# A change to a kernel

A Trainium2 kernel in Tile. Each change is traced through the code before it is run; then its result is given, and at the end why.

## The inputs

From the reference program:

~~~python
D_MODEL = 1024
BATCH = 1
SEQ = 256
DEPTH = 2
N_MIXERS = 2
Q_BLOCK = 128
ROPE_THETA = 10000.0
NORM_EPS = 1e-6
DIFF_HEAD_DIM = 64
DIFF_HEADS = D_MODEL // (2 * DIFF_HEAD_DIM)
DIFF_QK_WIDTH = DIFF_HEADS * 2 * DIFF_HEAD_DIM
DIFF_V_DIM = 2 * DIFF_HEAD_DIM
DIFF_V_WIDTH = DIFF_HEADS * DIFF_V_DIM
MLA_NOPE = 128
MLA_ROPE = 64
MLA_QK_DIM = MLA_NOPE + MLA_ROPE
MLA_V = 128
MLA_HEADS = D_MODEL // MLA_V
MLA_Q_LORA = 3 * D_MODEL // 8
MLA_KV_LORA = D_MODEL // 4
MLA_A_WIDTH = MLA_Q_LORA + MLA_KV_LORA + MLA_ROPE
N_GROUPS = 8
EXPERTS_PER_GROUP = 8
N_EXPERTS = N_GROUPS * EXPERTS_PER_GROUP
TOP_K = 2
EXPERT_FF = D_MODEL // 4
DEPTH_2 = 1
HEAD_DIM = 64
N_HEADS_SWA = D_MODEL // (2 * HEAD_DIM)
N_KV_SWA = max(1, N_HEADS_SWA // 4)
N_HEADS_FOX = D_MODEL // (2 * HEAD_DIM)
WINDOW = 128
BLOCK = 128
D_FF = ((8 * D_MODEL // 3 + 127) // 128) * 128
CONV_WIDTH = 3
EPS = 1e-6
NEG = -1e30
Q_A = N_HEADS_SWA * HEAD_DIM
KV_A = N_KV_SWA * HEAD_DIM
F_B = N_HEADS_FOX
def setup_inputs(seed=0):
    out = dict(first_inputs(seed))
    for name, value in second_inputs(seed + 1).items():
        if name != "x":
            out[name + "_2"] = value
    return out
def setup_inputs(seed=0):
    import zlib
    import numpy as np
    out = dict(_drawn_inputs(seed))
    spreads = {}
    factors = {'diff_lambda_k2': 4.106,
     'mla_q_a_norm': 5.603,
     'mla_kv_a_norm': 2.992,
     'mla_q_norm': 7.694,
     'mla_k_norm': 5.313,
     'moe_b_group': 3.882,
     'moe_b_expert': 3.93,
     'b_ada_2': 3.371,
     'g_attn_2': 7.717,
     'b_f_2': 3.42,
     'sinks_2': 170.309,
     'g_mlp_2': 4.803,
     'conv_b_2': 8.0}
    for name, (base, spread) in spreads.items():
        noise = np.random.default_rng([zlib.crc32(name.encode()), seed]).standard_normal(out[name].shape)
        drawn = base * np.exp(spread * noise) if base else spread * noise
        out[name] = __import__('jax').numpy.asarray(drawn.astype(out[name].dtype))
    for name, factor in factors.items():
        out[name] = (out[name] * factor).astype(out[name].dtype)
    return out
~~~

## The kernel

This version passes the check below. Parts that the changes do not touch are left out, as marked.

~~~python
import math
from contextlib import ExitStack
import concourse.bass as bass
import concourse.tile as tile
from concourse import mybir
from concourse.bass import ds, ts
from concourse._compat import with_exitstack
F32 = mybir.dt.float32
F32R = mybir.dt.float32r
I32 = mybir.dt.int32
AF = mybir.ActivationFunctionType
ALU = mybir.AluOpType
AX = mybir.AxisListType
ET = mybir.EngineType
PSUM = bass.MemoryType.PSUM
P = 128
T = 2
D = 1024
KD = 8
EPS = 1e-6
NEG = -1e30
BIG = 1000.0
CAP = 32
REGIONS = 16
FF2 = 2816
NFF = 22
D_IN = 2312
C_ID, C_MASK, C_ROPE, C_US, C_UI, C_IOTA, C_DIST, C_N = 0, 128, 512, 768, 896, 1024, 1064, 1448
ROWS = (("attn_norm", 16), ("ffn_norm", 16), ("g_attn_2", 8), ("g_mlp_2", 8), ("c_2", 8), ("diff_subln", 1),
        ("mla_q_a_norm", 3), ("mla_kv_a_norm", 2), ("mla_q_nope", 1), ("mla_k_nope", 1))
BCS = (("lq1", 64), ("lk1", 64), ("lq2", 64), ("lk2", 64), ("dq", 64), ("dk", 64), ("mq", 64), ("mk", 64),
       ("rb0", 72), ("rb1", 72), ("bf", 8), ("sinks", 8))
def offsets(table):
    o, n = {}, 0
    for name, k in table:
        o[name] = n
        n += k
    return o, n
VR, NROWS = offsets(ROWS)
BC, NBC = offsets(BCS)
def dram(ap, offset, dims):
    return bass.AP(tensor=ap.tensor, offset=ap.offset + offset, ap=dims)
def view(t, shape):
    v = t[:, :math.prod(shape)]
    if len(shape) == 2:
        v = v.rearrange("p (a b) -> p a b", a=shape[0])
    elif len(shape) == 3:
        v = v.rearrange("p (a b c) -> p a b c", a=shape[0], b=shape[1])
    elif len(shape) == 4:
        v = v.rearrange("p (a b c d) -> p a b c d", a=shape[0], b=shape[1], c=shape[2])
    return v
class Regions:
    def __init__(self, nc, pool, plan):
        self.nc, self.pool, self.plan = nc, pool, plan
        self.free = list(range(REGIONS))
        self.keep = 0
        self.spare, self.turn = [], 0
        self.loaded = 0
        self.tiles = {}
    def _tile(self, i, dt):
        return self.pool.tile([P, 2048], dt, tag=f"R{i}", name=f"R{i}")
    def take(self, shape, dt=F32):
        i = self.free.pop(0)
        self.keep = max(0, self.keep - 1)
        return view(self._tile(i, dt), shape), i
    def give(self, *ids):
        self.free.extend(ids)
        self.fill()
    def pieces(self, n):
        if n:
            self.spare = [self.free.pop(0) for _ in range(n)]
            self.turn = n + 1
            self.keep = max(0, self.keep - n)
        else:
            ids, self.spare = self.spare, []
            self.give(*ids)
    def pair(self):
        n = len(self.spare)
        self.turn = (self.turn + 1) % (n + 2)
        return self._tile(self.spare[self.turn], F32R) if self.turn < n else None
    def want(self, n):
        self.keep = n
        self.fill()
    def fill(self):
        while self.loaded < len(self.plan) and len(self.free) > self.keep:
            key, shape, src = self.plan[self.loaded]
            i = self.free.pop(0)
            v = view(self._tile(i, F32), shape)
            if len(src) == 1:
                self.nc.sync.dma_start(v, src[0])
            else:
                for sub, s in src:
                    self.nc.sync.dma_start(v[sub], s)
            self.tiles[key] = (v, i)
            self.loaded += 1
    def get(self, key):
        return self.tiles[key][0]
    def done(self, *keys):
        for key in keys:
            self.free.append(self.tiles.pop(key)[1])
        self.fill()
def ada_pieces(part):
    if part < 2:
        return [(("ada", part, k), k, 1, 2048 * part, 2048) for k in range(8)]
    return [(("ada", part, k), k, 2, 1024 * part, 1024) for k in range(0, 8, 2)]
def ada_plan(a, add, parts):
    for s in parts:
        for key, k, nk, c0, n in ada_pieces(s):
            add(key, (nk, n), dram(a["w_ada_2"], k * P * 6144 + c0, [[6144, P], [P * 6144, nk], [1, n]]))
            yield
    while True:
        yield
def moe_plan(a, add, i):
    E1 = 1024 * 256
    every = slice(None)
    add(("wr", i), (8, 72),
        ((every, every, slice(0, 8)), dram(a["moe_w_group"], i * D * 8, [[8, P], [1024, 8], [1, 8]])),
        ((every, every, slice(8, 72)), dram(a["moe_w_expert"], i * D * 64, [[64, P], [8192, 8], [1, 64]])))
    def down(g):
        base = (i * 64 + 4 * g) * E1
        for c in range(4):
            h, k = divmod(c, 2)
            add(("moe", i, g, "d", c), (4, 512),
                dram(a["moe_w_down"], base + k * 1024 + h * 512, [[2048, P], [E1, 4], [1, 512]]))
    for g in range(16):
        base = (i * 64 + 4 * g) * E1
        if g == 15:
            down(14)
        for c in range(4):
            for nm, w in (("g", a["moe_w_gate"]), ("u", a["moe_w_up"])):
                add(("moe", i, g, nm, c), (4, 512), dram(w, base + c * 512, [[2048, P], [E1, 4], [1, 512]]))
            if c == 1 and 0 < g < 15:
                down(g - 1)
    down(15)
def make_plan(a, stop):
    plan = []
    def add(key, shape, *src):
        plan.append((key, shape, src))
    def rows(name, w, ncol, k0, nk, c0, nc_):
        add(name, (nk, nc_), dram(w, k0 * P * ncol + c0, [[ncol, P], [P * ncol, nk], [1, nc_]]))
    for hf in range(2):
        for nm, base in (("q", 0), ("k", 1024), ("v", 2048)):
            for kh in range(2):
                rows(("diff", nm, hf, kh), a["diff_w_in"], 3072, 4 * kh, 4, base + 512 * hf, 512)
    ada = ada_plan(a, add, (0,))
    for _ in range(8):
        next(ada)
    for kh in range(4):
        rows(("diff_out", kh), a["diff_w_out"], 1024, 2 * kh, 2, 0, 1024)
    moe_plan(a, add, 0)
    for j, c0, n in ((1, 384, 320), (0, 0, 384)):
        for kh in range(2):
            rows(("mla_a", j, kh), a["mla_w_a"], 704, 4 * kh, 4, c0, n)
    for i in range(2):
        rows(("kvb", i), a["mla_w_kvb"], 2048, 0, 2, 1024 * i, 1024)
        for j in range(2):
            rows(("qb", 2 * i + j), a["mla_w_qb"], 1536, 0, 3, 384 * (2 * i + j), 384)
    for kh in range(4):
        rows(("mla_out", kh), a["mla_w_out"], 1024, 2 * kh, 2, 0, 1024)
    moe_plan(a, add, 1)
    w = a["w_in_2"]
    every = slice(None)
    ada = ada_plan(a, add, (1, 4))
    for kh in range(2):
        add(("mix", "kv", kh), (4, 264),
            ((every, every, slice(0, 256)),
             dram(w, 4 * kh * P * D_IN + 512, [[D_IN, P], [P * D_IN, 4], [1, 256]])),
            ((every, every, slice(256, 264)),
             dram(w, 4 * kh * P * D_IN + 2304, [[D_IN, P], [P * D_IN, 4], [1, 8]])))
    for nm, base in (("qa", 0), ("qb", 768), ("kb", 1280), ("vb", 1792)):
        for kh in range(2):
            rows(("mix", nm, kh), w, D_IN, 4 * kh, 4, base, 512)
            next(ada)
            next(ada)
    for kh in range(4):
        rows(("mix_out", kh), a["w_out_2"], 1024, 2 * kh, 2, 0, 1024)
    ada = ada_plan(a, add, (5,))
    for _ in range(4):
        next(ada)
    for i in range(11):
        rows(("up", 0, i), a["w_up_2"], 2 * FF2, 0, 8, 256 * i, 256)
        rows(("up", 1, i), a["w_up_2"], 2 * FF2, 0, 8, FF2 + 256 * i, 256)
        rows(("down", i), a["w_down_2"], 1024, 2 * i, 2, 0, 1024)
    ends = {1: ("diff_out", 3), 2: ("moe", 0, 15, "d", 3), 3: ("mla_out", 3), 4: ("moe", 1, 15, "d", 3),
            5: ("mix_out", 3)}
    if stop in ends:
        last = [i for i, pl in enumerate(plan) if pl[0] == ends[stop]][0]
        plan = plan[:last + 1]
    return plan
def staged(n, *stages):
    for step in range(n + len(stages) - 1):
        for s in reversed(range(len(stages))):
            if stages[s] is not None and 0 <= step - s < n:
                stages[s](step - s)
@with_exitstack
def tile_model(ctx: ExitStack, tc: tile.TileContext, a: dict, out: bass.AP, stop: int = 6):
    nc = tc.nc
    V, S, G, PE = nc.vector, nc.scalar, nc.gpsimd, nc.tensor
    cp = ctx.enter_context(tc.tile_pool(name="cp", bufs=1))
    sp = ctx.enter_context(tc.tile_pool(name="sp", bufs=1))
    rp = ctx.enter_context(tc.tile_pool(name="rp", bufs=1))
    pp = ctx.enter_context(tc.tile_pool(name="pp", bufs=1, space=PSUM))
    ctx.enter_context(tc.manual_schedule(engines={ET.SP}))
    def sb(shape, tag, bufs=1, dt=F32):
        return sp.tile(shape, dt, tag=tag, name=tag, bufs=bufs)
    def t2(shape):
        return view(sp.tile([P, 512], F32, tag="t2", name="t2", bufs=5), shape)
    def t15():
        return sp.tile([P, 384], F32, tag="t15", name="t15", bufs=8)
    def t1(shape, dt=F32):
        return view(sp.tile([P, 256], dt, tag="t1", name="t1", bufs=9), shape)
    def t4(shape, dt=F32):
        return view(sp.tile([P, 1024], dt, tag="t4", name="t4", bufs=4), shape)
    def phase(*shapes):
        room, o, out = sp.tile([P, 1152], F32, tag="phase", name="phase", bufs=1), 0, []
        for shape in shapes:
            out.append(view(room[:, o:], shape))
            o += math.prod(shape)
        assert o <= 1152
        return out
    def junk(shape):
        return view(sp.tile([P, 512], F32, tag="junk", name="junk", bufs=1), shape)
    def mm_ps():
        return pp.tile([P, 512], F32, tag="mm", name="mm", bufs=3)
    def ad_ps():
        return pp.tile([P, 512], F32, tag="ad", name="ad", bufs=1)
    turn = [0]
    def acc_ps(four):
        turn[0] = (turn[0] + 1) % 4
        return ad_ps() if four and turn[0] == 0 else mm_ps()
    def token_accs():
        return [[mm_ps(), mm_ps()], [mm_ps(), ad_ps()]]
    def sc_ps():
        return pp.tile([P, 512], F32, tag="sc", name="sc", bufs=2)
    def at_ps():
        return pp.tile([P, 512], F32, tag="at", name="at", bufs=2)
    x = cp.tile([P, T, D], F32, tag="x", name="x")
    for t in range(T):
        nc.sync.dma_start(x[:, t, :], dram(a["x"], t * P * D, [[D, P], [1, D]]))
    con = cp.tile([P, C_N], F32, tag="con", name="con")
# ... lines 241 to 243 left out
    bcs = cp.tile([P, NBC], F32, tag="bcs", name="bcs")
    ffng = cp.tile([P, 2, 8], F32, tag="ffng", name="ffng")
    reg = Regions(nc, rp, make_plan(a, stop))
# ... lines 247 to 259 left out
    def bc(name, n):
        return bcs[:, BC[name]:BC[name] + n]
    one = cp.tile([P, 1], F32, tag="one", name="one")
    V.memset(one, 1.0)
    ones = one.to_broadcast([P, P])
    def exp_log():
        S.preload_act_table_set("natural_log_exp_and_others")
# ... lines 267 to 269 left out
    vT = cp.tile([P, NROWS], F32, tag="vT", name="vT")
    V.tensor_copy(vT, pt[:, :NROWS])
    def vcol(nm, n, off=0):
        return vT[:, VR[nm] + off:VR[nm] + off + n]
    def rsqrt(y, u):
        shp = list(y.shape)
        a1 = sp.tile(shp, F32, tag="rs_a", name="rs_a", bufs=4)
        S.activation(a1, u, AF.Ln)
        S.activation(y, a1, AF.Exp, scale=-0.5)
        a2 = sp.tile(shp, F32, tag="rs_b", name="rs_b", bufs=4)
        V.tensor_tensor(a2, y, y, op=ALU.mult)
        V.scalar_tensor_tensor(a2, a2, -0.5, u, op0=ALU.mult, op1=ALU.mult)
        V.scalar_tensor_tensor(y, a2, 1.5, y, op0=ALU.add, op1=ALU.mult)
    def row_norm():
        ss = sb([P, T], "ms_ss", 2)
        S.activation(t4((D,)), x[:, 0, :], AF.Square, accum_out=ss[:, 0:1])
        V.tensor_tensor_reduce(out=t4((D,)), in0=x[:, 1, :], in1=x[:, 1, :], scale=1.0, scalar=0.0,
                               op0=ALU.mult, op1=ALU.add, accum_out=ss[:, 1:2])
        u = sb([P, T], "ms_u", 2)
        V.tensor_scalar(u, ss, 1.0 / D, EPS, op0=ALU.mult, op1=ALU.add)
        rs = sb([P, T], "rs", 2)
        rsqrt(rs, u)
        return u, rs
    fence = []
    def behind_fence():
        order = ExitStack()
        for ins in fence:
            order.enter_context(tc.issue_after(ins))
        return order
    def row_inverse(t):
        s = sb([P, 2], "ri_s", 2)
        for hf in range(2):
            S.activation(junk((512,)), x[:, t, ts(hf, 512)], AF.Square, accum_out=s[:, hf:hf + 1])
        u = sb([P, 1], "ri_u", 2)
        V.tensor_scalar(u, s[:, 0:1], 1.0 / D, EPS, op0=ALU.mult, op1=ALU.add)
        V.scalar_tensor_tensor(u, s[:, 1:2], 1.0 / D, u, op0=ALU.mult, op1=ALU.add)
        r = sb([P, 1], "ri_r", 2)
        rsqrt(r, u)
        return r
    def split(w):
        shape = tuple(w.shape[1:])
        room = reg.pair()
        if room is None:
            hi, lo = t4(shape, F32R), t4(shape, F32R)
        else:
            hi, lo = view(room[:, 0:1024], shape), view(room[:, 1024:2048], shape)
        with behind_fence():
            S.activation(hi, w, AF.Copy)
            V.tensor_tensor(lo, w, hi.bitcast(F32), op=ALU.subtract)
        return hi, lo
    def split_to(hi, lo, src, scale=None):
        if scale is None:
            first = S.activation(hi, src, AF.Copy)
            V.tensor_tensor(lo, src, hi.bitcast(F32), op=ALU.subtract)
        else:
            first = S.activation(hi, src, AF.Copy, scale=scale)
            V.scalar_tensor_tensor(lo, src, scale, hi.bitcast(F32), op0=ALU.mult, op1=ALU.subtract)
        return first.ins
    def mm3(acc, lt, rt, start, stop, **kw):
        PE.matmul(acc, lhsT=lt[0], rhs=rt[0], start=start, stop=False, **kw)
        PE.matmul(acc, lhsT=lt[0], rhs=rt[1], start=False, stop=False, **kw)
        PE.matmul(acc, lhsT=lt[1], rhs=rt[0], start=False, stop=stop, **kw)
    cs = cp.tile([P, 8], F32, tag="cs", name="cs")
# ... lines 333 to 337 left out
    modT = cp.tile([P, 6, 8], F32, tag="modT", name="modT")
    garow = cp.tile([P, 512], F32, tag="garow", name="garow")
    class Ada:
        def __init__(self, *parts, room=ad_ps):
            self.todo = [(s, pc) for s in parts for pc in ada_pieces(s)]
            self.room = room
# ... lines 344 to 377 left out
    def gate_row(vec):
        m = 512 if vec == 2 else 256
        halves = []
        for hf in range(2):
# ... lines 382 to 389 left out
        return halves
    def transposed(src, evac):
        for kp in range(4):
            pt = sc_ps() if kp % 2 else at_ps()
            for k2 in range(2):
                for t in range(T):
                    tr = PE.transpose(pt[:, 256 * k2 + 128 * t:256 * k2 + 128 * t + 128], src(t, 2 * kp + k2), ident)
            for k2 in range(2):
                evac(2 * kp + k2, pt[:, ts(k2, 256)])
        return tr.ins
    def gained_hT(src, gain, shift=None):
        hi, r0 = reg.take((KD, 256), F32R)
        lo, r1 = reg.take((KD, 256), F32R)
        def ev(k, ps):
            if shift is None:
                split_to(hi[:, k, :], lo[:, k, :], ps, gain[:, k:k + 1])
            else:
                m = t1((256,))
                V.tensor_scalar(m, ps, gain[:, k:k + 1], shift[:, k:k + 1], op0=ALU.mult, op1=ALU.add)
                split_to(hi[:, k, :], lo[:, k, :], m)
        return (hi, lo), (r0, r1), transposed(src, ev)
# ... lines 411 to 414 left out
        for key, n in wkeys:
# ... lines 416 to 448 left out
    def add_to_x(accs, gate=None):
        for t in range(T):
            for hf in range(2):
                xs = x[:, t, ts(hf, 512)]
                if gate is None:
                    V.tensor_tensor(xs, xs, accs[t][hf], op=ALU.add)
                else:
                    tmp = t2((512,))
                    V.tensor_tensor(tmp, accs[t][hf], gate[hf], op=ALU.mult)
                    V.tensor_tensor(xs, xs, tmp, op=ALU.add)
    def rope_tables(rt, gq, gk):
        for i, nm in enumerate((gq, gk)):
            g = bc(nm, 64)
            for t in range(T):
                G.tensor_tensor(rt[:, i, t, 0, :], ropec[:, t, 0, :], g, op=ALU.mult)
                G.tensor_tensor(rt[:, i, t, 1, 0:32], ropec[:, t, 1, 0:32], g[:, 32:64], op=ALU.mult)
                G.tensor_tensor(rt[:, i, t, 1, 32:64], ropec[:, t, 1, 32:64], g[:, 0:32], op=ALU.mult)
    def rope(dst, src, rt, i, t, n):
        ta = t2((n, 64))
        tb = t2((n, 64))
        V.tensor_tensor(ta, src, rt[:, i, t, 0:1, :].to_broadcast([P, n, 64]), op=ALU.mult)
        for hf in range(2):
            V.tensor_tensor(tb[:, :, 32 * hf:32 * hf + 32], src[:, :, 32 - 32 * hf:64 - 32 * hf],
                            rt[:, i, t, 1:2, 32 * hf:32 * hf + 32].to_broadcast([P, n, 32]), op=ALU.mult)
        G.tensor_tensor(dst, ta, tb, op=ALU.add)
    def softmax_scores(ps, dst, m0, m1, maxes):
        V.tensor_tensor_reduce(out=dst[:, 0:128], in0=ps[:, 0:128], in1=m0, scale=1.0, scalar=-3.0e38,
                               op0=ALU.add, op1=ALU.max, accum_out=maxes[0])
        V.tensor_tensor_reduce(out=dst[:, 128:384], in0=ps[:, 128:384], in1=m1, scale=1.0, scalar=-3.0e38,
                               op0=ALU.add, op1=ALU.max, accum_out=maxes[1])
    QT = ((0, slice(0, 128)), (1, slice(128, 384)))
    def probsT(pc):
        pt = at_ps()
        for b in range(3):
            PE.transpose(pt[:, ts(b, P)], pc[:, ts(b, P)], ident)
        pT = t15()
        S.activation(pT, pt[:, 0:384], AF.Copy)
        return pT
# ... lines 487 to 510 left out
    cT = cp.tile([P, 4, 44], F32, tag="cT", name="cT")
    def conv_columns():
        cw = t1((2, P))[0:88]
        G.dma_start(cw, a["p_conv"])
        pt = at_ps()
        for j in range(2):
            PE.transpose(pt[:, 88 * j:88 * j + 88], cw[:, j, :], ident[0:88, 0:88])
        S.activation(cT, pt[:, 0:176].rearrange("p (a b) -> p a b", a=4), AF.Copy)
    lam_init = 0.8 - 0.6 * math.exp(-0.3 * 0)
    def diff_attention():
        reg.pieces(2)
        hT, hr, _ = gained_hT(lambda t, k: x[:, t, ts(k, P)], vcol("attn_norm", 8))
# ... lines 523 to 527 left out
        def factors():
            lt = t1((2, 64))
            ls = sb([P, 2], "ls")
            nlam = sb([P, 1], "nlam")
            V.tensor_tensor(lt[:, 0, :], bc("lq1", 64), bc("lk1", 64), op=ALU.mult)
            V.tensor_tensor(lt[:, 1, :], bc("lq2", 64), bc("lk2", 64), op=ALU.mult)
            V.tensor_reduce(ls, lt, axis=AX.X, op=ALU.add)
            S.activation(ls, ls, AF.Exp)
            V.scalar_tensor_tensor(nlam, ls[:, 1:2], -lam_init, ls[:, 0:1], op0=ALU.add, op1=ALU.subtract)
            sub8 = sb([P, 1], "sub8")
            V.tensor_scalar(sub8, vcol("diff_subln", 1), 1.0 - lam_init, None, op0=ALU.mult)
            return nlam, sub8
        nlam, sub8 = factors()
        vreg, rv = reg.take((2, T, 512))
        held = [rv]
        oT = None
        state = {}
        for hf in range(2):
# ... lines 546 to 548 left out
            for n_, nm in enumerate("qk"):
                dst = qkreg[:, n_].rearrange("p t (g d) -> p t g d", g=8)
                sums = sb([P, T, 8], "sums" + nm, 2)
                def ev(t, ps, n_=n_, dst=dst, sums=sums):
                    pv = ps.rearrange("p (g d) -> p g d", g=8)
                    sq = t2((8, 64))
                    S.activation(sq, pv, AF.Square)
                    V.tensor_reduce(sums[:, t, :], sq, axis=AX.X, op=ALU.add)
                    rope(dst[:, t], pv, rt, n_, t, 8)
# ... lines 558 to 572 left out
            def evv(t, ps, v=v):
                S.activation(v[:, t, :], ps, AF.Copy, scale=rs[:, t:t + 1])
# ... lines 575 to 593 left out
                nm_ = sb([P, T, 2], "nm", 3)
# ... lines 595 to 634 left out
            def stage_c(hh, hf=hf):
                o, ro = state[hh]
                for t in range(T):
                    V.tensor_scalar(o[:, t, :], o[:, t, :], ro[:, t:t + 1], None, op0=ALU.mult)
                pt = at_ps()
                for t in range(T):
                    PE.transpose(pt[:, ts(t, P)], o[:, t, :], ident)
                h = 4 * hf + hh
                split_to(oT[0][:, h, :], oT[1][:, h, :], pt[:, 0:256], sub8)
# ... lines 644 to 650 left out
    def moe(i, held):
# ... lines 652 to 654 left out
        def ev(k, ps):
            dst = xT[k // 4][:, k % 4, :]
            if k % 2:
                S.activation(dst, ps, AF.Copy)
            else:
                V.tensor_copy(dst, ps)
# ... lines 661 to 670 left out
        lg, em, sel, rk, wf = phase((T, 72), (T, 8, 8), (T, 64), (T, 64), (T, 64))
# ... lines 672 to 682 left out
        def b8(z):
            return z.to_broadcast([P, T, 8])
        def first_max(src, tag):
            mx = sb([P, T, 1], tag + "mx")
            V.tensor_reduce(mx, src, axis=AX.X, op=ALU.max)
            eq = sb([P, T, 8], tag + "eq")
            V.tensor_tensor(eq, src, b8(mx), op=ALU.is_equal)
            V.scalar_tensor_tensor(eq, eq, -100.0, io8b, op0=ALU.mult, op1=ALU.add)
            mi = sb([P, T, 1], tag + "mi")
            V.tensor_reduce(mi, eq, axis=AX.X, op=ALU.min)
            oh = sb([P, T, 8], tag + "oh")
            V.tensor_tensor(oh, eq, b8(mi), op=ALU.is_equal)
            return mx, oh
# ... lines 696 to 716 left out
        PE.matmul(pc[:, 0:64], lhsT=ones, rhs=sel[:, 1, :], start=False, stop=True)
        V.scalar_tensor_tensor(rk, sel, -BIG, pk[:, 0:128].rearrange("p (t e) -> p t e", t=2),
                               op0=ALU.mult, op1=ALU.add)
        def combine():
            ge = sb([P, T, 8], "ge")
            V.tensor_tensor(ge, gl, b8(gmx), op=ALU.subtract)
            S.activation(ge, ge, AF.Exp)
            gs = sb([P, T, 1], "gs")
            V.tensor_reduce(gs, ge, axis=AX.X, op=ALU.add)
            ed = sb([P, T, 1], "ed")
            V.tensor_tensor(ed, m2, m1, op=ALU.subtract)
            S.activation(ed, ed, AF.Exp)
            w1 = sb([P, T, 1], "w1")
            V.scalar_tensor_tensor(w1, ed, 1.0, gs, op0=ALU.add, op1=ALU.mult)
            V.reciprocal(w1, w1)
            w2 = sb([P, T, 1], "w2")
            V.tensor_tensor(w2, ed, w1, op=ALU.mult)
            ow = sb([P, T, 8], "ow")
            V.tensor_tensor(ow, o1, b8(w1), op=ALU.mult)
            ow2 = sb([P, T, 8], "ow2")
            V.tensor_tensor(ow2, o2, b8(w2), op=ALU.mult)
            V.tensor_tensor(ow, ow, ow2, op=ALU.add)
            for t in range(T):
                V.tensor_tensor(wf[:, t].rearrange("p (g e) -> p g e", g=8),
                                goh[:, t, :, None].to_broadcast([P, 8, 8]),
                                ow[:, t, None, :].to_broadcast([P, 8, 8]), op=ALU.mult)
            cmx = sb([1, 16], "cmx")
            V.tensor_reduce(cmx, pc[0:1, 0:64].rearrange("p (g e) -> p g e", g=16), axis=AX.X, op=ALU.max)
            cnt = sb([1, 16], "cnt", 1, I32)
            V.tensor_copy(cnt, cmx)
            return cnt
        sl4 = iota[:, 0:32][:, None, :].to_broadcast([P, 4, 32])
        reg.done(("wr", i))
        ovx = [t2((4, P)) for _ in range(2)]
        ovy = [sp.tile([P, 512], F32R, tag="t2", name="t2", bufs=5) for _ in range(2)]
# ... lines 752 to 755 left out
        r2 = sb([P, T, 4], "r2")
        def one_hot(rks, ov=False):
            gm = view(ov4[0], (T, 4, 32)) if ov else t1((T, 4, 32))
            for t in range(T):
                V.tensor_tensor(gm[:, t], sl4, rks[:, t, :, None].to_broadcast([P, 4, 32]), op=ALU.is_equal)
            return gm
        def gather_half(gm, xg, hb):
            pg = sc_ps()
            for k4 in range(4):
                for t in range(T):
                    PE.matmul(pg[:, ts(k4, P)], lhsT=h[:, t, 4 * hb + k4, :], rhs=gm[:, t].rearrange("p a b -> p (a b)"),
                              start=(t == 0), stop=(t == 1))
            V.tensor_tensor(xg[hb], pg.rearrange("p (k n) -> p k n", k=4),
                            gain[:, 4 * hb:4 * hb + 4, None].to_broadcast([P, 4, P]), op=ALU.mult)
        def slots():
            xg = t4((KD, P))
            return [xg[:, 0:4, :], xg[:, 4:8, :]]
        def gather(rks, ov=False):
            gm = one_hot(rks, ov)
            xg = ovx if ov else slots()
            for hb in range(2):
                gather_half(gm, xg, hb)
            return gm, xg
        def scatter_matrix(g, gm, ov=False):
            gw = view(ov4[1], (T, 4, 32)) if ov else t1((T, 4, 32))
            for t in range(T):
                V.tensor_tensor(gw[:, t], gm[:, t], wf[:, t, 4 * g:4 * g + 4, None].to_broadcast([P, 4, 32]),
                                op=ALU.mult)
            ptr = at_ps()
            for t in range(T):
                PE.transpose(ptr[:, ts(t, P)], gm[:, t].rearrange("p a b -> p (a b)"), ident)
            for t in range(T):
                PE.matmul(ptr[:, 256:257], lhsT=gw[:, t].rearrange("p a b -> p (a b)"), rhs=one,
                          start=(t == 0), stop=(t == 1))
            sc = ovs if ov else t1((256,), F32R)
            S.activation(sc, ptr[:, 0:256], AF.Copy)
            ws = ovw1 if ov else sb([P, 1], "ws", 2)
            V.tensor_copy(ws, ptr[:, 256:257])
            return sc, ws
        def gate_up_chunk(g, pgu, xg, c):
            for nm, co in (("g", 0), ("u", 256)):
                w = reg.get(("moe", i, g, nm, c))
                for kk in range(2):
                    for j in range(4):
                        gate_up_mm(pgu, xg, 2 * c + kk, j, co, w[:, j, ts(kk, 256)])
        def gate_up(g, xg, ov=False):
            pgu = ad_ps()
            for c in range(4):
                gate_up_chunk(g, pgu, xg, c)
            return hidden_T(hidden(pgu, ov), ov)
        def gate_up_mm(pgu, xg, k, j, co, w):
            PE.matmul(pgu[32 * j:32 * j + 32, co:co + 256], lhsT=xg[k // 4][:, k % 4, 32 * j:32 * j + 32], rhs=w,
                      start=(k == 0 and co == 0), stop=(k == 7), skip_group_check=True)
        def hidden(pgu, ov=False):
            hid = ov4[3][:, 0:256] if ov else t1((256,))
            S.activation(hid, pgu[:, 0:256], AF.Silu)
            hd = ov4[0][:, 0:256] if ov else t1((256,))
            V.tensor_tensor(hd, hid, pgu[:, 256:512], op=ALU.mult)
            return hd
        def hidden_T(hd, ov=False):
            pt = at_ps()
            for k in range(2):
                PE.transpose(pt[:, ts(k, P)], hd.rearrange("p (q k) -> p k q", k=2)[:, k, :], ident)
            hT2 = view(ov4[1], (2, P)) if ov else t1((2, P))
            V.tensor_copy(hT2, pt[:, 0:256].rearrange("p (k n) -> p k n", k=2))
            return hT2
        def down_mm(g, hT2):
            pys = []
            for hf in range(2):
                py = mm_ps()
                for k in range(2):
                    w = reg.get(("moe", i, g, "d", 2 * hf + k))
                    for j in range(4):
                        PE.matmul(py[32 * j:32 * j + 32, :], lhsT=hT2[:, k, 32 * j:32 * j + 32], rhs=w[:, j, :],
                                  start=(k == 0), stop=(k == 1))
                pys.append(py)
            return pys
        def weighted(pys, hf, ws, ov=False, tables=False):
            if ov:
                y = ovy
            else:
                room = t4((2, 512), F32R)
                y = [room[:, 0, :], room[:, 1, :]]
            ins = split_to(y[0], y[1], pys[hf], ws)
            if tables:
                with tc.issue_after(ins):
                    exp_log()
            return y
        def scatter(hf, sc, y):
            pos = [mm_ps() for _ in range(T)]
            for part in range(2):
                for t in range(T):
                    PE.matmul(pos[t], lhsT=sc[:, ts(t, P)], rhs=y[part], start=(part == 0), stop=(part == 1))
            for t in range(T):
                xs = x[:, t, ts(hf, 512)]
                V.tensor_tensor(xs, xs, pos[t], op=ALU.add)
        def down_more(g, hT2, sc):
            pys = down_mm(g, hT2)
            for hf in range(2):
                scatter(hf, sc[0], weighted(pys, hf, sc[1], True))
        def more_rounds(g):
            V.tensor_scalar(r2, r2, float(CAP), None, op0=ALU.subtract)
            gm, xg = gather(r2, True)
            sc = scatter_matrix(g, gm, True)
            pgu = ad_ps()
            for c in range(4):
                for w, co in ((a["moe_w_gate"], 0), (a["moe_w_up"], 256)):
                    for j in range(4):
                        G.dma_start(ovw, dram(w, (i * 64 + 4 * g + j) * 1024 * 256 + c * 512, [[2048, P], [1, 512]]))
                        for kk in range(2):
                            gate_up_mm(pgu, xg, 2 * c + kk, j, co, ovw[:, ts(kk, 256)])
            down_more(g, hidden_T(hidden(pgu, True), True), sc)
        def rounds(g, n, first):
            with tc.If(n > first * CAP):
                with tc.For_i(0, (n - first * CAP + CAP - 1) // CAP, 1):
                    more_rounds(g)
        def further(g):
            V.tensor_scalar(r2, rk[:, :, 4 * g:4 * g + 4], float(CAP), None, op0=ALU.subtract)
            gm_o, xg_o = gather(r2, True)
            return xg_o, scatter_matrix(g, gm_o, True)
        def beyond(g, n, more):
            with tc.If(n > CAP):
                if g:
                    down_more(g, *more)
                    rounds(g, n, 2)
                else:
                    V.tensor_copy(r2, rk[:, :, 0:4])
                    rounds(0, n, 1)
        gm, xg = one_hot(rk[:, :, 0:4]), slots()
        pgu = ad_ps()
        for c in range(4):
            if c % 2 == 0:
                gather_half(gm, xg, c // 2)
            gate_up_chunk(0, pgu, xg, c)
            reg.done(*[("moe", i, 0, nm, c) for nm in "gu"])
        cnt = combine()
        last = None
        for g in range(15):
            n = nc.values_load(cnt[0:1, g:g + 1], min_val=0, max_val=256)
            if g:
                pgu = ad_ps()
                for c in range(2):
                    gate_up_chunk(g, pgu, xg, c)
                n_, hT2, sc, more = last
                pys = down_mm(g - 1, hT2)
                ys = [weighted(pys, hf, sc[1]) for hf in range(2)]
                for c in range(2, 4):
                    gate_up_chunk(g, pgu, xg, c)
            hd = hidden(pgu)
            if g:
                for hf in range(2):
                    scatter(hf, sc[0], ys[hf])
                beyond(g - 1, n_, more)
                reg.done(*[("moe", i, g - 1, "d", c) for c in range(4)])
            more = None
            if g:
                with tc.If(n > CAP):
                    xg_o, sc_o = further(g)
                    pgu = ad_ps()
                    for c in range(4):
                        gate_up_chunk(g, pgu, xg_o, c)
                    more = (hidden_T(hidden(pgu, True), True), sc_o)
                reg.done(*[("moe", i, g, nm, c) for c in range(4) for nm in "gu"])
            sc = scatter_matrix(g, gm)
            gm, xg = one_hot(rk[:, :, 4 * g + 4:4 * g + 8]), slots()
            gather_half(gm, xg, 0)
            hT2 = hidden_T(hd)
            gather_half(gm, xg, 1)
            last = (n, hT2, sc, more)
        reg.want(8)
        with tc.manual_schedule(engines={ET.PE}):
            n = nc.values_load(cnt[0:1, 15:16], min_val=0, max_val=256)
            n_, hT2, sc, more = last
            pys = down_mm(14, hT2)
            for hf in range(2):
                scatter(hf, sc[0], weighted(pys, hf, sc[1]))
            beyond(14, n_, more)
            reg.done(*[("moe", i, 14, "d", c) for c in range(4)])
            pgu, pgu_o = ad_ps(), mm_ps()
            for c in range(2):
                gate_up_chunk(15, pgu, xg, c)
            with tc.If(n > CAP):
                xg_o, sc_o = further(15)
                for c in range(2):
                    gate_up_chunk(15, pgu_o, xg_o, c)
            for c in range(2, 4):
                gate_up_chunk(15, pgu, xg, c)
            hd = hidden(pgu)
            sc = scatter_matrix(15, gm)
            hT2 = hidden_T(hd)
            with tc.If(n > CAP):
                for c in range(2, 4):
                    gate_up_chunk(15, pgu_o, xg_o, c)
                more = (hidden_T(hidden(pgu_o, True), True), sc_o)
            reg.done(*[("moe", i, 15, nm, c) for c in range(4) for nm in "gu"])
            beyond(15, n, more)
            pys = down_mm(15, hT2)
            for hf in range(2):
                scatter(hf, sc[0], weighted(pys, hf, sc[1], tables=hf == 0))
        reg.want((7, 9)[i])
        reg.done(*[("moe", i, 15, "d", c) for c in range(4)])
        reg.give(rh)
    def mla():
        reg.pieces(2)
        hT, hr, _ = gained_hT(lambda t, k: x[:, t, ts(k, P)], vcol("attn_norm", 8, 8))
        aa, raa = reg.take((T, 704))
        aT0, ra0 = reg.take((KD, 256), F32R)
        aT1, ra1 = reg.take((KD, 256), F32R)
        aT = (aT0, aT1)
        sa = sb([P, T, 3], "sa")
        ga = vcol("mla_q_a_norm", 5)
        def columns(j, c0, n, width):
            def ev(t, ps):
                S.activation(junk((n,)), ps[:, 0:n], AF.Square, accum_out=sa[:, t, j:j + 1])
                V.tensor_copy(aa[:, t, c0:c0 + width], ps)
            gemm_tok(hT, [(("mla_a", j, kh), 4) for kh in range(2)], width, ev)
        def normed(j, c0, n):
            ua = sb([P, T], "ua", 2)
            V.scalar_tensor_tensor(ua, sa[:, :, j], 1.0 / n, epsp, op0=ALU.mult, op1=ALU.add)
            ra = sb([P, T], "ra", 2)
            rsqrt(ra, ua)
            S.activation(aa[:, 0, c0:c0 + n], aa[:, 0, c0:c0 + n], AF.Copy, scale=ra[:, 0:1])
            V.tensor_scalar(aa[:, 1, c0:c0 + n], aa[:, 1, c0:c0 + n], ra[:, 1:2], None, op0=ALU.mult)
            for k in range(c0 // P, (c0 + n) // P):
                pt = at_ps()
                for t in range(T):
                    PE.transpose(pt[:, ts(t, P)], aa[:, t, ts(k, P)], ident)
                split_to(aT0[:, k, :], aT1[:, k, :], pt[:, 0:256], ga[:, k:k + 1])
# ... lines 984 to 990 left out
        columns(0, 0, 384, 384)
        reg.want(6)
        reg.give(*hr)
        normed(0, 0, 384)
# ... lines 995 to 1002 left out
        held = []
        oT = None
        state = {}
        for i in range(2):
# ... lines 1007 to 1014 left out
            ks = sb([P, T, 4], "ks", 2)
            w = reg.get(("kvb", i))
            for c in range(2):
                ws = split(w[:, :, ts(c, 512)])
                for t in range(T):
                    ps = acc_ps(True)
                    for k in range(2):
                        mm3(ps, [z[:, 3 + k, ts(t, P)] for z in aT], [z[:, k, :] for z in ws], k == 0, k == 1)
                    hh = 2 * c
                    pv = ps.rearrange("p (h s d) -> p h s d", h=2, s=2)
# ... lines 1025 to 1027 left out
                    S.activation(vv[:, t, hh:hh + 2, :], pv[:, :, 1, :], AF.Copy)
            reg.done(("kvb", i))
            uk = sb([P, T, 4], "uk", 2)
            V.tensor_tensor(uk, ks, sa[:, :, 2:3].to_broadcast([P, T, 4]), op=ALU.add)
# ... lines 1032 to 1039 left out
            for j2 in range(2):
                w = reg.get(("qb", 2 * i + j2))
                accs = [acc_ps(True) for _ in range(T)]
                for b, m in ((0, 2), (2, 1)):
                    ws = split(w[:, b:b + m, :])
                    for kk in range(m):
                        for t in range(T):
                            mm3(accs[t][:, 0:384], [z[:, b + kk, ts(t, P)] for z in aT], [z[:, kk, :] for z in ws],
                                b + kk == 0, b + kk == 2)
                for t in range(T):
# ... lines 1050 to 1093 left out
            def stage_b(h, vv=vv, i=i):
                pT = probsT(state[h])
                po = at_ps()
                PE.matmul(po[:, 0:256], lhsT=vv[:, 0, h, :], rhs=pT[:, 0:256], start=True, stop=False,
                          skip_group_check=True)
                PE.matmul(po[:, 128:256], lhsT=vv[:, 1, h, :], rhs=pT[:, 256:384], start=False, stop=True,
                          skip_group_check=True)
                split_to(oT[0][:, 4 * i + h, :], oT[1][:, 4 * i + h, :], po[:, 0:256])
# ... lines 1102 to 1121 left out
    def mixer():
# ... lines 1123 to 1130 left out
        def evkv(t, ps):
            for r in range(2):
                V.tensor_copy(kd[:, t, :, :].rearrange("p (v r) d -> p v r d", r=2)[:, :, r, :],
                              ps[:, 0:128].rearrange("p (v d) -> p v d", v=2))
            S.activation(va[:, t].rearrange("p a b -> p (a b)"), ps[:, 128:256], AF.Copy)
            V.tensor_tensor(fl[:, t, :], ps[:, 256:264], bc("bf", 8), op=ALU.add)
        gemm_tok(hT, [(("mix", "kv", kh), 4) for kh in range(2)], 264, evkv)
        def ev_to(dst):
            def f(t, ps):
                (S.activation(dst[:, t, :], ps, AF.Copy) if t else V.tensor_copy(dst[:, t, :], ps))
            return f
# ... lines 1142 to 1163 left out
        state = {}
        def pair_T(src):
            pt = at_ps()
            for t in range(T):
                PE.transpose(pt[:, ts(t, P)], src(t), ident)
            dst = t1((256,))
            V.tensor_copy(dst, pt[:, 0:256])
            return dst
        def av(po, c, v0, v1, pT):
            rs_ = slice(64 * c, 64 * c + 64)
            PE.matmul(po[rs_, 0:256], lhsT=v0, rhs=pT[:, 0:256], start=True, stop=False, skip_group_check=True)
            PE.matmul(po[rs_, 128:256], lhsT=v1, rhs=pT[:, 256:384], start=False, stop=True, skip_group_check=True)
# ... lines 1176 to 1191 left out
        def swa_b(h):
            hp, c = divmod(h, 2)
            if c == 0:
                state["po"] = at_ps()
            pT = probsT(state[h])
            av(state["po"], c, va[:, 0, hp // 2, :], va[:, 1, hp // 2, :], pT)
            if c == 1:
                split_to(oT[0][:, hp, :], oT[1][:, hp, :], state["po"][:, 0:256])
# ... lines 1200 to 1213 left out
        def fox_b(h):
            hp, c = divmod(h, 2)
            if c == 0:
                state["po"] = at_ps()
            pT = probsT(state[h])
            av(state["po"], c, vb[:, 0, ts(h, 64)], vb[:, 1, ts(h, 64)], pT)
            if c == 1:
                split_to(oT[0][:, 4 + hp, :], oT[1][:, 4 + hp, :], state["po"][:, 0:256])
        staged(8, swa_a, None, swa_b)
        for nm, dst in (("qb", qb), ("kb", kb), ("vb", vb)):
# ... lines 1224 to 1230 left out
    def mlp(held):
# ... lines 1232 to 1238 left out
        def up(j):
# ... lines 1240 to 1263 left out
            state[j] = hs
        def down(j):
            i, j2 = divmod(j, 2)
            if j == NFF - 2:
                state["gate"] = gate_row(5)
            hs = state.pop(j)
            ws = split(reg.get(("down", i))[:, j2, :])
            for t in range(T):
                for hf in range(2):
                    mm3(accs[t][hf], [z[:, ts(t, P)] for z in hs], [z[:, ts(hf, 512)] for z in ws],
                        j == 0, j == NFF - 1)
            if j2 == 1:
                reg.done(("up", 0, i), ("up", 1, i), ("down", i))
# ... lines 1277 to 1294 left out
    held = diff_attention()
# ... lines 1296 to 1298 left out
        held = mla()
# ... lines 1300 to 1302 left out
        held = mixer()
# ... lines 1304 to 1308 left out
_WEIGHTS = ['x', 'diff_w_in', 'diff_w_out', 'mla_w_a', 'mla_w_qb', 'mla_w_kvb', 'mla_w_out', 'moe_w_group',
# ... lines 1310 to 1352 left out
def kernel(**inputs):
# ... lines 1354 to 1360 left out
    for name, a in _arrays(inputs).items():
        arrays[f"in_{name}_dram"] = a
        args[name] = nc.dram_tensor(f"in_{name}_dram", a.shape, _mybir.dt.from_np(a.dtype),
                                    kind="ExternalInput").ap()
    out = nc.dram_tensor("out_0_dram", (1, 256, 1024), _mybir.dt.float32, kind="ExternalOutput").ap()
# ... lines 1366 to 1370 left out
~~~

## The check

Each version is built for the chip and then run in the instruction-level simulator with its race detector on. The run must end, and the outputs must be finite and agree with the reference within bounds. A version can fail by a data race, a semaphore race, a deadlock, NaN or inf, wrong values, a read of memory that it has not written, or a refusal by the build. The simulator fills memory that was never written with NaN and refuses most reads of bytes that still belong to an earlier tile. Tile gives a tile its slot at its first write; tiles of one tag take their slots in the order in which the code first writes them, while other ready work may be reordered; a deadlock over slots is found when the kernel is built. The race detector takes semaphore waits and drains, with what follows from them, as order. Queue order serves between TensorE's matmuls and transposes, except in the row-tile case below; on another engine it does not order a compute instruction's write after an earlier compute instruction's read, whatever the distance. It also counts as data races, when nothing orders them, two engines on one PSUM bank and 32-partition quadrant, reads included; two matmuls from different row tiles of one tiling mode into one bank and quadrant; and two Pool instructions in which different Q7 cores both read or both write the same 16 partitions, the cores being counted from each operand's start partition. A wait on an engine's compute instruction covers its earlier compute instructions. Most reads of SBUF or PSUM bytes last written under another tensor's name are refused, padding included.

## Change 1, to the kernel above

~~~diff
--- before.py
+++ after.py
@@ -85,9 +85,10 @@
         while self.loaded < len(self.plan) and len(self.free) > self.keep:
             key, shape, src = self.plan[self.loaded]
             i = self.free.pop(0)
-            v = view(self._tile(i, F32), shape)
+            whole = self._tile(i, F32)
+            v = view(whole, shape)
             if len(src) == 1:
-                self.nc.sync.dma_start(v, src[0])
+                self.nc.sync.dma_start(whole if key[0] == "moe" else v, src[0])
             else:
                 for sub, s in src:
                     self.nc.sync.dma_start(v[sub], s)
@@ -116,22 +117,11 @@
     add(("wr", i), (8, 72),
         ((every, every, slice(0, 8)), dram(a["moe_w_group"], i * D * 8, [[8, P], [1024, 8], [1, 8]])),
         ((every, every, slice(8, 72)), dram(a["moe_w_expert"], i * D * 64, [[64, P], [8192, 8], [1, 64]])))
-    def down(g):
-        base = (i * 64 + 4 * g) * E1
-        for c in range(4):
-            h, k = divmod(c, 2)
-            add(("moe", i, g, "d", c), (4, 512),
-                dram(a["moe_w_down"], base + k * 1024 + h * 512, [[2048, P], [E1, 4], [1, 512]]))
     for g in range(16):
-        base = (i * 64 + 4 * g) * E1
-        if g == 15:
-            down(14)
-        for c in range(4):
-            for nm, w in (("g", a["moe_w_gate"]), ("u", a["moe_w_up"])):
-                add(("moe", i, g, nm, c), (4, 512), dram(w, base + c * 512, [[2048, P], [E1, 4], [1, 512]]))
-            if c == 1 and 0 < g < 15:
-                down(g - 1)
-    down(15)
+        for nm, w, shape in (("g", a["moe_w_gate"], (8, 256)), ("u", a["moe_w_up"], (8, 256)),
+                             ("d", a["moe_w_down"], (2, 1024))):
+            for j in range(4):
+                add(("moe", i, g, nm, j), shape, dram(w, (i * 64 + 4 * g + j) * E1, [[2048, P], [1, 2048]]))
 def make_plan(a, stop):
     plan = []
     def add(key, shape, *src):
@@ -792,17 +782,11 @@
             ws = ovw1 if ov else sb([P, 1], "ws", 2)
             V.tensor_copy(ws, ptr[:, 256:257])
             return sc, ws
-        def gate_up_chunk(g, pgu, xg, c):
-            for nm, co in (("g", 0), ("u", 256)):
-                w = reg.get(("moe", i, g, nm, c))
-                for kk in range(2):
-                    for j in range(4):
-                        gate_up_mm(pgu, xg, 2 * c + kk, j, co, w[:, j, ts(kk, 256)])
-        def gate_up(g, xg, ov=False):
-            pgu = ad_ps()
-            for c in range(4):
-                gate_up_chunk(g, pgu, xg, c)
-            return hidden_T(hidden(pgu, ov), ov)
+        def expand(g, nm, pgu, xg):
+            ws = [reg.get(("moe", i, g, nm, j)) for j in range(4)]
+            for k in range(KD):
+                for j in range(4):
+                    gate_up_mm(pgu, xg, k, j, 0 if nm == "g" else 256, ws[j][:, k, :])
         def gate_up_mm(pgu, xg, k, j, co, w):
             PE.matmul(pgu[32 * j:32 * j + 32, co:co + 256], lhsT=xg[k // 4][:, k % 4, 32 * j:32 * j + 32], rhs=w,
                       start=(k == 0 and co == 0), stop=(k == 7), skip_group_check=True)
@@ -820,14 +804,14 @@
             V.tensor_copy(hT2, pt[:, 0:256].rearrange("p (k n) -> p k n", k=2))
             return hT2
         def down_mm(g, hT2):
+            ws = [reg.get(("moe", i, g, "d", j)) for j in range(4)]
             pys = []
             for hf in range(2):
                 py = mm_ps()
                 for k in range(2):
-                    w = reg.get(("moe", i, g, "d", 2 * hf + k))
                     for j in range(4):
-                        PE.matmul(py[32 * j:32 * j + 32, :], lhsT=hT2[:, k, 32 * j:32 * j + 32], rhs=w[:, j, :],
-                                  start=(k == 0), stop=(k == 1))
+                        PE.matmul(py[32 * j:32 * j + 32, :], lhsT=hT2[:, k, 32 * j:32 * j + 32],
+                                  rhs=ws[j][:, k, ts(hf, 512)], start=(k == 0), stop=(k == 1))
                 pys.append(py)
             return pys
         def weighted(pys, hf, ws, ov=False, tables=False):
@@ -857,7 +841,7 @@
             V.tensor_scalar(r2, r2, float(CAP), None, op0=ALU.subtract)
             gm, xg = gather(r2, True)
             sc = scatter_matrix(g, gm, True)
-            pgu = ad_ps()
+            pgu = mm_ps()
             for c in range(4):
                 for w, co in ((a["moe_w_gate"], 0), (a["moe_w_up"], 256)):
                     for j in range(4):
@@ -873,87 +857,89 @@
             V.tensor_scalar(r2, rk[:, :, 4 * g:4 * g + 4], float(CAP), None, op0=ALU.subtract)
             gm_o, xg_o = gather(r2, True)
             return xg_o, scatter_matrix(g, gm_o, True)
+        def hint(what, g):
+            tc.mark_branch_hint_location(f"{what}{i}_{g}", hint="LikelyTaken", engines=(ET.PE,))
         def beyond(g, n, more):
-            with tc.If(n > CAP):
+            with tc.If(n > CAP, label=f"beyond{i}_{g}"):
                 if g:
                     down_more(g, *more)
                     rounds(g, n, 2)
                 else:
                     V.tensor_copy(r2, rk[:, :, 0:4])
                     rounds(0, n, 1)
-        gm, xg = one_hot(rk[:, :, 0:4]), slots()
-        pgu = ad_ps()
-        for c in range(4):
-            if c % 2 == 0:
-                gather_half(gm, xg, c // 2)
-            gate_up_chunk(0, pgu, xg, c)
-            reg.done(*[("moe", i, 0, nm, c) for nm in "gu"])
-        cnt = combine()
+        def done(g, *names):
+            reg.done(*[("moe", i, g, nm, j) for nm in names for j in range(4)])
+        gm, xg = gather(rk[:, :, 0:4])
         last = None
-        for g in range(15):
-            n = nc.values_load(cnt[0:1, g:g + 1], min_val=0, max_val=256)
-            if g:
+        with tc.manual_schedule(engines={ET.PE}):
+            for g in range(15):
+                n = nc.values_load(cnt[0:1, g:g + 1], min_val=0, max_val=256) if g else None
+                if g:
+                    n_, hT2, sc, more = last
+                    hint("beyond", g - 1)
+                    pys = down_mm(g - 1, hT2)
+                    ys = [weighted(pys, hf, sc[1]) for hf in range(2)]
                 pgu = ad_ps()
-                for c in range(2):
-                    gate_up_chunk(g, pgu, xg, c)
-                n_, hT2, sc, more = last
-                pys = down_mm(g - 1, hT2)
-                ys = [weighted(pys, hf, sc[1]) for hf in range(2)]
-                for c in range(2, 4):
-                    gate_up_chunk(g, pgu, xg, c)
-            hd = hidden(pgu)
-            if g:
-                for hf in range(2):
-                    scatter(hf, sc[0], ys[hf])
-                beyond(g - 1, n_, more)
-                reg.done(*[("moe", i, g - 1, "d", c) for c in range(4)])
-            more = None
-            if g:
-                with tc.If(n > CAP):
-                    xg_o, sc_o = further(g)
-                    pgu = ad_ps()
-                    for c in range(4):
-                        gate_up_chunk(g, pgu, xg_o, c)
-                    more = (hidden_T(hidden(pgu, True), True), sc_o)
-                reg.done(*[("moe", i, g, nm, c) for c in range(4) for nm in "gu"])
-            sc = scatter_matrix(g, gm)
-            gm, xg = one_hot(rk[:, :, 4 * g + 4:4 * g + 8]), slots()
-            gather_half(gm, xg, 0)
-            hT2 = hidden_T(hd)
-            gather_half(gm, xg, 1)
-            last = (n, hT2, sc, more)
-        reg.want(8)
-        with tc.manual_schedule(engines={ET.PE}):
+                expand(g, "g", pgu, xg)
+                if g:
+                    for hf in range(2):
+                        scatter(hf, sc[0], ys[hf])
+                    beyond(g - 1, n_, more)
+                    done(g - 1, "d")
+                    hint("further", g)
+                else:
+                    done(0, "g")
+                expand(g, "u", pgu, xg)
+                hd = hidden(pgu)
+                more = None
+                if g:
+                    with tc.If(n > CAP, label=f"further{i}_{g}"):
+                        xg_o, sc_o = further(g)
+                        pgu = ad_ps()
+                        for nm in "gu":
+                            expand(g, nm, pgu, xg_o)
+                        more = (hidden_T(hidden(pgu, True), True), sc_o)
+                    done(g, "g", "u")
+                else:
+                    done(0, "u")
+                    cnt = combine()
+                    n = nc.values_load(cnt[0:1, 0:1], min_val=0, max_val=256)
+                sc = scatter_matrix(g, gm)
+                gm, xg = one_hot(rk[:, :, 4 * g + 4:4 * g + 8]), slots()
+                gather_half(gm, xg, 0)
+                hT2 = hidden_T(hd)
+                gather_half(gm, xg, 1)
+                last = (n, hT2, sc, more)
+            reg.want(8)
             n = nc.values_load(cnt[0:1, 15:16], min_val=0, max_val=256)
             n_, hT2, sc, more = last
+            hint("beyond", 14)
             pys = down_mm(14, hT2)
+            ys = [weighted(pys, hf, sc[1]) for hf in range(2)]
+            pgu = ad_ps()
+            expand(15, "g", pgu, xg)
             for hf in range(2):
-                scatter(hf, sc[0], weighted(pys, hf, sc[1]))
+                scatter(hf, sc[0], ys[hf])
             beyond(14, n_, more)
-            reg.done(*[("moe", i, 14, "d", c) for c in range(4)])
-            pgu, pgu_o = ad_ps(), mm_ps()
-            for c in range(2):
-                gate_up_chunk(15, pgu, xg, c)
+            done(14, "d")
+            pgu_o = mm_ps()
             with tc.If(n > CAP):
                 xg_o, sc_o = further(15)
-                for c in range(2):
-                    gate_up_chunk(15, pgu_o, xg_o, c)
-            for c in range(2, 4):
-                gate_up_chunk(15, pgu, xg, c)
+                expand(15, "g", pgu_o, xg_o)
+            expand(15, "u", pgu, xg)
             hd = hidden(pgu)
             sc = scatter_matrix(15, gm)
             hT2 = hidden_T(hd)
             with tc.If(n > CAP):
-                for c in range(2, 4):
-                    gate_up_chunk(15, pgu_o, xg_o, c)
+                expand(15, "u", pgu_o, xg_o)
                 more = (hidden_T(hidden(pgu_o, True), True), sc_o)
-            reg.done(*[("moe", i, 15, nm, c) for c in range(4) for nm in "gu"])
+            done(15, "g", "u")
             beyond(15, n, more)
             pys = down_mm(15, hT2)
             for hf in range(2):
                 scatter(hf, sc[0], weighted(pys, hf, sc[1], tables=hf == 0))
         reg.want((7, 9)[i])
-        reg.done(*[("moe", i, 15, "d", c) for c in range(4)])
+        done(15, "d")
         reg.give(rh)
     def mla():
         reg.pieces(2)
~~~

### Trace

1. Hunks in order.
 - `fill`: the tile is named `whole`; for "moe" keys the DMA writes `whole`, [128, 2048], rather than the view.
 - `moe_plan`: per group the order becomes g×4, u×4, d×4, one piece per expert j, with views (8,256), (8,256), (2,1024).
 - `expand` replaces `gate_up_chunk`/`gate_up`; it fills one half of `pgu` (co 0 or 256).
 - `down_mm`: weights are indexed by j, then `[:, k, ts(hf, 512)]`.
 - `more_rounds`: `pgu` moves from tag ad (1 slot) to mm (3 slots).
 - `hint`, labels on `tc.If`, helper `done`.
 - Main loop: now under manual PE order; down of g-1 first, gate of g, scatter, `beyond`, up of g, `hidden`, `further`. `combine` moves into g = 0.
 - Tail for group 15: reordered the same way.

2. Are the bytes the same? Before, gate chunk c for expert j read offset c*512 with partition step 2048, 512 elements; kk picked 256 of them. So k = 2c+kk sat at 2048p + 256k. Now the piece is 2048 contiguous elements per partition, and `ws[j][:, k, :]` is at 256k: equal. Down before: `k * 1024 + h * 512`; now (2,1024) at k, `ts(hf, 512)` gives 1024k + 512hf: equal. The base (i*64+4g+j)*E1 equals the old base plus j*E1. The source [[2048,P],[1,2048]] has the shape of `whole`, and 8*256 = 2*1024 = 2048, so no byte of the tile is left unwritten. Each `key` is a tuple, so `key[0]` is sound. The end marker ("moe", i, 15, "d", 3) still exists.

3. Is every key in `reg.tiles` when `get` is called? Lines 661 to 670 and 752 to 755 are partly out of sight, so the room is bounded from the old code. At g = 1 the old code needed gate/up of group 1 (8 pieces) and down of group 0 (4) loaded together, with only `done` calls since the start of group 0. So at least 12 regions serve the weights. New g = 0: g and u of 0 need 8, then d0 makes 12. New g = 1: d0 + g1 = 8 are needed; after `done(0,"d")`, g1 + u1 = 8. A middle trip, g = 7, is the same. At g = 14, after `done(14,"g","u")`, at least 12 hold d14, g15, u15.

4. Does `reg.want(8)` starve d15? With 15 regions in use: d14, g15, u15 and three of d15 are loaded, free 0. `done(14,"d")` gives free 4, no fill. `done(15,"g","u")` gives free 12 > 8, and four pieces load, the first being the last of d15. With 12 in use and 3 kept: free 3, 7, then 15, and seven load, all of d15 among them. Both happen before `beyond(15, ...)` and `down_mm(15, ...)`. Afterwards loading again stops on the same count, so the later phases see the same totals under other ids.

5. Accumulation bits in `pgu`. `start=(k == 0 and co == 0)`: for each j the g half at k = 0 clears the bank over quadrant j, sets columns 0–255, and leaves 256–511 clear. The u half at k = 0 has start False; the Trainium skill's PSUM page says that it overwrites where the bit is clear. Could anything set those bits between the halves? `scatter` and `beyond` run between; `scatter` uses mm banks. `more_rounds` formerly took `ad_ps()`, which would have needed the one ad slot while `pgu` is half filled; it is now `mm_ps()`. Inside `beyond`, `down_more` uses mm, `gather` sc, `scatter_matrix` and `hidden_T` at. The ad bank is untouched. Call order in the loop makes g precede u; group 15's `pgu_o` does the same across its two Ifs, with the same condition.

6. mm slots. Trip g: pys0 and pys1 take two; pos0 the third; pos1 needs pys0, released by `weighted`, which needs no later PE work. For hf = 1 the slot of pys1 comes free through `weighted`, and those of the first pos pair through Vector adds. In `beyond`, outer mm tiles are finished; `more_rounds` takes one for `pgu`, read by `hidden` before `down_mm` takes two, and one slot is free besides. `down_more` then peaks at pys1 plus two pos = 3. In the tail `pgu_o` is first written after `beyond(14, ...)` and last read by `hidden(pgu_o, True)`, ahead of `beyond(15, ...)`. No excess.

7. ad slot. Trip g writes `pgu` after trip g-1's `hidden` or the `further` block's own `hidden(pgu, True)`; inside `further` the outer `pgu` has been read by `hd = hidden(pgu)` already. No PE wait points at later PE work.

8. SBUF slots. t4: xg(g) plus two ys = 3 of 4; xg(g+1) is first written after the scatters. In the tail, xg(15) plus two ys is 3. t1: on entering a trip gm, sc, hT2 live; then gm, hid, hd; then gm, hd, gw, sc, and next gm, sc, hd, hT2. About five at once; even if `ov4` (not printed) took four of the nine, five fit. Fewer are live than before, since `hidden` now follows the scatters.

9. Is `combine` too late for anything? It writes `wf`, first read by `scatter_matrix(0, gm)`, after it. `cnt` is written before `values_load(cnt[0:1, 0:1])`, and trips g ≥ 1 load from it. The PSUM tile `pc` stays live over `gather` (sc, twice) and the two expands (ad), the very tags used before `combine` formerly; `hidden` takes no PSUM. So PE in strict order cannot need pc's slot before `combine` reads it. Its allocation line is left out, but that comparison does not rest on it.

10. Overflow state. `further(g)` writes `r2`, `ovs`, `ovw1`, `ov4[1]`; `beyond(g, ...)` reads them in trip g+1 ahead of `further(g+1)`. For g = 0, `V.tensor_copy(r2, rk[:, :, 0:4])` seeds r2 before the loop. In group 15 `further(15)` stays behind `beyond(14, ...)`. No live value is overwritten.

11. Queue cycles. SP emits each refill behind the `done` naming the last reader; PE follows program order; the other engines depend on earlier text only. PE, SP and the Ifs agree with text order, and no PE wait points at later PE work (step 7), so no cycle forms. The SP values load for g = 0 now stands after `combine`, which needs no refill emitted later.

12. Scalar tables: Silu of group 0 may precede Exp of `combine`. The Trainium skill's ScalarE page says a load is put before each activation that needs one; only time is spent.

13. Hints. hint("beyond", g-1) pairs with `beyond{i}_{g-1}`, hint("further", g) with `further{i}_{g}`, hint("beyond", 14) with the tail. Names are unique by i and g, and each hint stands before its If at the same nesting. How the builder treats labels is not visible; the Trainium skill does not say.

14. Weighing: no fault was found. The riskiest access is the half-filled ad bank held over `beyond`, closed by `pgu = mm_ps()` in `more_rounds`; next is `get` of d15, closed by the fill in `done(15, "g", "u")`. What remains is a builder refusal around hints or an unseen slot. The forecast is a pass.

Verdict before the run: it passes the check (chance of passing: 82 in 100).

### Result

The version passed the check.

## Why change 1 passed

A near version deadlocked:

~~~text
DeadlockException: Deadlock detected!
Tile phase_10275 (needed by I-10276, InstTensorTensor from kernel.py::453) is waiting for a slot of tag 'phase' (without tag= or offset=, a tile's tag is its name) of pool 'sp' (bufs=1); all of that tag's slots are held by phase_1581.
Tile ad_1990 (needed by I-1923, BassTileConditionalBlock from kernel.py::863) is waiting for a slot of tag 'ad' (without tag= or offset=, a tile's tag is its name) of pool 'pp' (bufs=1); all of that tag's slots are held by ad_1874.
If the tiles on a line above must be live at the same time, raise bufs= for their tag or give some of them another tag.
  line 1352, in kernel: with _tile.TileContext(nc) as tc:
~~~

From that version to this one:

~~~diff
--- before.py
+++ after.py
@@ -842,5 +842,5 @@
             gm, xg = gather(r2, True)
             sc = scatter_matrix(g, gm, True)
-            pgu = ad_ps()
+            pgu = mm_ps()
             for c in range(4):
                 for w, co in ((a["moe_w_gate"], 0), (a["moe_w_up"], 256)):
~~~

`pgu` holds the only slot of tag `ad` (`bufs=1`) while it is half filled. `expand(g, "g", pgu, xg)` comes first, then the scatters and `beyond(g - 1, n_, more)`, and only later `expand(g, "u", pgu, xg)` and `hidden(pgu)`, its last reader. Under `tc.manual_schedule(engines={ET.PE})` the PE keeps that text order, so nothing inside `beyond` may need `ad`.

`beyond` reaches `more_rounds` through `rounds`, whose accumulator is now `pgu = mm_ps()`. Tag `mm` has three slots, and the outer `pys` and `pos` tiles can be released by then without later PE work.

The near version had `pgu = ad_ps()` on that one line. Its message says that `ad_1990`, needed by `I-1923`, a `BassTileConditionalBlock`, waits for tag `ad`, held by `ad_1874`. Counted from the hunk header of change 1, line 863 is the `tc.If` of `beyond`, and the only `ad` tile written inside that block is the `pgu` of `more_rounds`. So `ad_1990` is that tile and `ad_1874` the outer half-filled `pgu`: the block waits for a release that stands behind it in PE order. The `phase_10275` line is likely a consequence, a later phase behind the stalled `phase_1581`. The rule is from the check and the code: a slot goes to a new tile only after the old tile's last access. The old order ran `hidden(pgu)` before `beyond`, which let `more_rounds` share `ad`.

The trace in hindsight. The forecast was right. Step 5 decided it: it named "the one ad slot while `pgu` is half filled" and closed it with `mm_ps()`, which is the near version's failure and its cure. Step 6 rightly found room in the three `mm` slots. Recounted: step 4's two cases load four and seven pieces, the last of d15 in both; step 8's three `t4` tiles stand. The size of `ov4` in step 8, the allocation of `pc` in step 9 and the builder's treatment of labels in step 13 rested on unprinted lines or builder behaviour; the result settles that this build accepts the hints and finds slots. It settles nothing about the chip.

To carry over. When a reorder under a manual PE schedule puts a conditional block between the two halves of a PSUM accumulation, check every tile allocated inside that block, nested helpers included, against the tag and `bufs` of the tile held open across it.
